# MLA meta-token path: stacked high/low latents for the value projection, and duplicated meta probabilities

A Trainium2 kernel in raw Bass, reviewed for correctness before it was run.

## The reference

~~~python
import math
import jax, jax.numpy as jnp
from jax import lax
import numpy as np
D_MODEL = 2048
BATCH = 1
SEQ = 256
DEPTH = 1
CHUNK = 64
N_META = 16
LEFT_PAD = CHUNK - N_META
Q_BLOCK = 128
MLA_HEADS = 16
Q_LORA = 512
KV_LORA = 512
QK_NOPE = 128
QK_ROPE = 64
V_HEAD = 128
MLA_WIDTH = MLA_HEADS * V_HEAD
MLA_SCALE = (QK_NOPE + QK_ROPE) ** -0.5
RET_HEADS = 8
RET_DK = 256
RET_DV = 256
RET_WIDTH = RET_HEADS * RET_DV
ROPE_BASE = 10000.0
IN_SIZES = (Q_LORA, KV_LORA, QK_ROPE, RET_HEADS * RET_DK, RET_HEADS * RET_DK, RET_WIDTH, RET_WIDTH, D_MODEL, D_MODEL)
IN_WIDTH = sum(IN_SIZES)
N_GROUPS = 4
EXPERTS_PER_GROUP = 8
N_EXPERTS = N_GROUPS * EXPERTS_PER_GROUP
TOP_K = 2
D_FF_EXPERT = 512
MOE_BLOCK = 128
ALPHA = (2.0 * DEPTH) ** 0.25
BETA = (8.0 * DEPTH) ** -0.25
LN_EPS = 1e-5
kernel_name = 'hybrid_mla_retention_hmoe_deepnorm'
def layer_norm(x, g, b):
    xf = x.astype(jnp.float32)
    mu = jnp.mean(xf, -1, keepdims=True)
    var = jnp.mean(jnp.square(xf - mu), -1, keepdims=True)
    y = (xf - mu) * lax.rsqrt(var + LN_EPS) * g.astype(jnp.float32) + b.astype(jnp.float32)
    return y.astype(x.dtype)
def rms_norm(x, g):
    xf = x.astype(jnp.float32)
    y = xf * lax.rsqrt(jnp.mean(jnp.square(xf), -1, keepdims=True) + LN_EPS) * g.astype(jnp.float32)
    return y.astype(x.dtype)
def rope_tables(pos, dim):
    inv = ROPE_BASE ** (-jnp.arange(0, dim, 2, dtype=jnp.float32) / dim)
    ang = pos.astype(jnp.float32)[:, None] * inv[None, :]
    return jnp.cos(ang), jnp.sin(ang)
def apply_rope(x, cos, sin):
    xf = x.astype(jnp.float32)
    x1, x2 = jnp.split(xf, 2, axis=-1)
    return jnp.concatenate([x1 * cos - x2 * sin, x2 * cos + x1 * sin], axis=-1).astype(x.dtype)
def split_columns(t, sizes):
    outs, start = [], 0
    for s in sizes:
        outs.append(t[..., start:start + s])
        start += s
    return outs
def mla_branch(c_q, c_kv, k_r, w_uq, w_ukv, cq_g, ckv_g, cos, sin, valid, cid):
    bn, lp, _ = c_q.shape
    q = (rms_norm(c_q, cq_g) @ w_uq).reshape(bn, lp, MLA_HEADS, QK_NOPE + QK_ROPE)
    q_nope = q[..., :QK_NOPE]
    q_rope = apply_rope(q[..., QK_NOPE:], cos[:, None, :], sin[:, None, :])
    kv = (rms_norm(c_kv, ckv_g) @ w_ukv).reshape(bn, lp, MLA_HEADS, QK_NOPE + V_HEAD)
    k_nope, v = kv[..., :QK_NOPE], kv[..., QK_NOPE:]
    k_rope = apply_rope(k_r, cos, sin)
    nb = lp // Q_BLOCK
    def to_blocks(t):
        return t.reshape(bn, nb, Q_BLOCK, *t.shape[2:]).swapaxes(0, 1)
    def attend(args):
        qn, qr, qcid = args
        s = (jnp.einsum('bqhd,bkhd->bhqk', qn, k_nope) + jnp.einsum('bqhd,bkd->bhqk', qr, k_rope)).astype(jnp.float32) * MLA_SCALE
        mask = valid[None, :] & (cid[None, :] <= qcid[:, None])
        s = jnp.where(mask[None, None], s, -1e30)
        p = jax.nn.softmax(s, axis=-1).astype(v.dtype)
        return jnp.einsum('bhqk,bkhd->bqhd', p, v)
    o = lax.map(attend, (to_blocks(q_nope), to_blocks(q_rope), cid.reshape(nb, Q_BLOCK)))
    return o.swapaxes(0, 1).reshape(bn, lp, MLA_WIDTH)
def retention_branch(q, k, v, g, gn_g, cos, sin):
    bn, lp, _ = q.shape
    q = apply_rope(q.reshape(bn, lp, RET_HEADS, RET_DK), cos[:, None, :], sin[:, None, :]).astype(jnp.float32)
    k = apply_rope(k.reshape(bn, lp, RET_HEADS, RET_DK), cos[:, None, :], sin[:, None, :]).astype(jnp.float32) * (RET_DK ** -0.5)
    v = v.reshape(bn, lp, RET_HEADS, RET_DV).astype(jnp.float32)
    log_gamma = jnp.log(1.0 - 2.0 ** (-5.0 - jnp.arange(RET_HEADS, dtype=jnp.float32)))
    j = jnp.arange(CHUNK, dtype=jnp.float32)
    diff = j[:, None] - j[None, :]
    intra = jnp.where(diff[None] >= 0, jnp.exp(jnp.maximum(diff, 0.0)[None] * log_gamma[:, None, None]), 0.0)
    xi = jnp.exp((j + 1.0)[:, None] * log_gamma[None, :])
    zeta = jnp.exp((CHUNK - 1.0 - j)[:, None] * log_gamma[None, :])
    gamma_chunk = jnp.exp(CHUNK * log_gamma)
    nc = lp // CHUNK
    def chunks(t):
        return t.reshape(bn, nc, CHUNK, RET_HEADS, t.shape[-1]).swapaxes(0, 1)
    def step(state, inp):
        qc, kc, vc = inp
        s = jnp.einsum('bnhd,bmhd->bhnm', qc, kc) * intra[None]
        o = jnp.einsum('bhnm,bmhe->bnhe', s, vc) + jnp.einsum('bnhd,bhde->bnhe', qc, state) * xi[None, :, :, None]
        state = state * gamma_chunk[None, :, None, None] + jnp.einsum('bmhd,bmhe->bhde', kc * zeta[None, :, :, None], vc)
        return state, o
    state0 = jnp.zeros((bn, RET_HEADS, RET_DK, RET_DV), jnp.float32)
    _, o = lax.scan(step, state0, (chunks(q), chunks(k), chunks(v)))
    o = o.swapaxes(0, 1).reshape(bn, lp, RET_HEADS, RET_DV)
    mu = jnp.mean(o, -1, keepdims=True)
    var = jnp.mean(jnp.square(o - mu), -1, keepdims=True)
    o = ((o - mu) * lax.rsqrt(var + LN_EPS)).reshape(bn, lp, RET_WIDTH) * gn_g.astype(jnp.float32)
    return (jax.nn.silu(g.astype(jnp.float32)) * o).astype(g.dtype)
def mixer_stage(h, w_in, w_uq, w_ukv, cq_g, ckv_g, ret_gn_g, w_pa, w_pb, w_out):
    bn, length, _ = h.shape
    lp = -(-(LEFT_PAD + length) // Q_BLOCK) * Q_BLOCK
    hp = jnp.pad(h, ((0, 0), (LEFT_PAD, lp - LEFT_PAD - length), (0, 0)))
    proj = hp @ w_in
    c_q, c_kv, k_r, rq, rk, rv, rg, ga, gb = split_columns(proj, IN_SIZES)
    idx = jnp.arange(lp)
    cid = idx // CHUNK
    valid = (idx >= LEFT_PAD) & (idx < LEFT_PAD + length)
    pos = idx - LEFT_PAD
    cos_a, sin_a = rope_tables(pos, QK_ROPE)
    cos_b, sin_b = rope_tables(pos, RET_DK)
    o_a = mla_branch(c_q, c_kv, k_r, w_uq, w_ukv, cq_g, ckv_g, cos_a, sin_a, valid, cid)
    o_b = retention_branch(rq, rk, rv, rg, ret_gn_g, cos_b, sin_b)
    sl = slice(LEFT_PAD, LEFT_PAD + length)
    merged = jax.nn.sigmoid(ga[:, sl]) * (o_a[:, sl] @ w_pa) + jax.nn.sigmoid(gb[:, sl]) * (o_b[:, sl] @ w_pb)
    return merged @ w_out
def grouped_expert_ffn(xf, e_id, w1, w3, w2):
    n_tok, d = xf.shape
    n_assign = e_id.shape[0]
    n_blocks = -(-n_assign // MOE_BLOCK) + N_EXPERTS
    cap = n_blocks * MOE_BLOCK
    order = jnp.argsort(e_id)
    e_sorted = e_id[order]
    counts = jnp.bincount(e_id, length=N_EXPERTS)
    starts = jnp.cumsum(counts) - counts
    padded = (counts + MOE_BLOCK - 1) // MOE_BLOCK * MOE_BLOCK
    p_end = jnp.cumsum(padded)
    p_start = p_end - padded
    slot_sorted = (p_start[e_sorted] + jnp.arange(n_assign) - starts[e_sorted]).astype(jnp.int32)
    slot = jnp.zeros((n_assign,), jnp.int32).at[order].set(slot_sorted)
    tok_of_slot = jnp.full((cap,), n_tok, jnp.int32).at[slot].set(jnp.arange(n_assign, dtype=jnp.int32) // TOP_K)
    x_slots = jnp.concatenate([xf, jnp.zeros((1, d), xf.dtype)], axis=0)[tok_of_slot].reshape(n_blocks, MOE_BLOCK, d)
    blk_e = jnp.minimum(jnp.searchsorted(p_end, jnp.arange(n_blocks) * MOE_BLOCK, side='right'), N_EXPERTS - 1)
    def ffn(args):
        xb, e = args
        return (jax.nn.silu(xb @ w1[e]) * (xb @ w3[e])) @ w2[e]
    y = lax.map(ffn, (x_slots, blk_e)).reshape(cap, d)
    return y[slot]
def hier_moe(h, w_group, b_group, w_expert, b_expert, w1, w3, w2):
    bn, length, d = h.shape
    n_tok = bn * length
    xf = h.reshape(n_tok, d)
    tok = jnp.arange(n_tok)
    g_logits = (xf @ w_group).astype(jnp.float32)
    g_sel = jnp.argmax(g_logits + b_group.astype(jnp.float32), axis=-1)
    g_prob = jax.nn.softmax(g_logits, axis=-1)[tok, g_sel]
    e_logits = (xf @ w_expert).astype(jnp.float32).reshape(n_tok, N_GROUPS, EXPERTS_PER_GROUP)[tok, g_sel]
    e_bias = b_expert.astype(jnp.float32).reshape(N_GROUPS, EXPERTS_PER_GROUP)[g_sel]
    _, e_local = lax.top_k(e_logits + e_bias, TOP_K)
    e_w = jax.nn.softmax(jnp.take_along_axis(e_logits, e_local, axis=-1), axis=-1) * g_prob[:, None]
    e_id = (g_sel[:, None] * EXPERTS_PER_GROUP + e_local).reshape(-1).astype(jnp.int32)
    y = grouped_expert_ffn(xf, e_id, w1, w3, w2)
    out = jnp.einsum('nkd,nk->nd', y.reshape(n_tok, TOP_K, d), e_w.astype(y.dtype))
    return out.reshape(bn, length, d)
def setup_inputs(seed: int = 0) -> dict:
    key = jax.random.key(seed)
    ks = jax.random.split(key, 24)
    f32 = jnp.float32
    def nrm(k, shape, scale):
        return jax.random.normal(k, shape, f32) * scale
    return {
        'x': nrm(ks[0], (BATCH, SEQ, D_MODEL), 1.0),
        'meta': nrm(ks[1], (N_META, D_MODEL), 1.0),
        'ln_in_g': 1.0 + nrm(ks[2], (D_MODEL,), 0.02),
        'ln_in_b': nrm(ks[3], (D_MODEL,), 0.02),
        'w_in': nrm(ks[4], (DEPTH, D_MODEL, IN_WIDTH), D_MODEL ** -0.5),
        'w_uq': nrm(ks[5], (DEPTH, Q_LORA, MLA_HEADS * (QK_NOPE + QK_ROPE)), Q_LORA ** -0.5),
        'w_ukv': nrm(ks[6], (DEPTH, KV_LORA, MLA_HEADS * (QK_NOPE + V_HEAD)), KV_LORA ** -0.5),
        'cq_g': 1.0 + nrm(ks[7], (DEPTH, Q_LORA), 0.02),
        'ckv_g': 1.0 + nrm(ks[8], (DEPTH, KV_LORA), 0.02),
        'ret_gn_g': 1.0 + nrm(ks[9], (DEPTH, RET_WIDTH), 0.02),
        'w_pa': nrm(ks[10], (DEPTH, MLA_WIDTH, D_MODEL), BETA * MLA_WIDTH ** -0.5),
        'w_pb': nrm(ks[11], (DEPTH, RET_WIDTH, D_MODEL), BETA * RET_WIDTH ** -0.5),
        'w_out': nrm(ks[12], (DEPTH, D_MODEL, D_MODEL), BETA * D_MODEL ** -0.5),
        'ln1_g': 1.0 + nrm(ks[13], (DEPTH, D_MODEL), 0.02),
        'ln1_b': nrm(ks[14], (DEPTH, D_MODEL), 0.02),
        'w_group': nrm(ks[15], (DEPTH, D_MODEL, N_GROUPS), D_MODEL ** -0.5),
        'b_group': nrm(ks[16], (DEPTH, N_GROUPS), 0.01),
        'w_expert': nrm(ks[17], (DEPTH, D_MODEL, N_EXPERTS), D_MODEL ** -0.5),
        'b_expert': nrm(ks[18], (DEPTH, N_EXPERTS), 0.01),
        'w1': nrm(ks[19], (DEPTH, N_EXPERTS, D_MODEL, D_FF_EXPERT), D_MODEL ** -0.5),
        'w3': nrm(ks[20], (DEPTH, N_EXPERTS, D_MODEL, D_FF_EXPERT), D_MODEL ** -0.5),
        'w2': nrm(ks[21], (DEPTH, N_EXPERTS, D_FF_EXPERT, D_MODEL), BETA * D_FF_EXPERT ** -0.5),
        'ln2_g': 1.0 + nrm(ks[22], (DEPTH, D_MODEL), 0.02),
        'ln2_b': nrm(ks[23], (DEPTH, D_MODEL), 0.02),
    }
def reference(x, meta, ln_in_g, ln_in_b, w_in, w_uq, w_ukv, cq_g, ckv_g, ret_gn_g, w_pa, w_pb, w_out, ln1_g, ln1_b, w_group, b_group, w_expert, b_expert, w1, w3, w2, ln2_g, ln2_b):
    bn = x.shape[0]
    h = jnp.concatenate([jnp.broadcast_to(meta[None].astype(x.dtype), (bn, N_META, D_MODEL)), x], axis=1)
    h = layer_norm(h, ln_in_g, ln_in_b)
    for l in range(DEPTH):
        mix = mixer_stage(h, w_in[l], w_uq[l], w_ukv[l], cq_g[l], ckv_g[l], ret_gn_g[l], w_pa[l], w_pb[l], w_out[l])
        h = layer_norm(ALPHA * h + mix, ln1_g[l], ln1_b[l])
        ffn = hier_moe(h, w_group[l], b_group[l], w_expert[l], b_expert[l], w1[l], w3[l], w2[l])
        h = layer_norm(ALPHA * h + ffn, ln2_g[l], ln2_b[l])
    return h[:, N_META:]
_drawn_inputs = setup_inputs
def setup_inputs(seed=0):
    import zlib
    import numpy as np
    out = dict(_drawn_inputs(seed))
    spreads = {}
    factors = {'w_uq': 2.671,
     'cq_g': 8.0,
     'ckv_g': 8.0,
     'ret_gn_g': 32.166,
     'b_expert': 16.603,
     'ln2_g': 22.495,
     'ln2_b': 22.981,
     'b_group': 40.806}
    for name, (base, spread) in spreads.items():
        noise = np.random.default_rng([zlib.crc32(name.encode()), seed]).standard_normal(out[name].shape)
        drawn = base * np.exp(spread * noise) if base else spread * noise
        out[name] = __import__('jax').numpy.asarray(drawn.astype(out[name].dtype))
    for name, factor in factors.items():
        out[name] = (out[name] * factor).astype(out[name].dtype)
    return out
~~~

## The kernel before

This version passed the check below.

Parts that the change does not touch are left out, as marked.

~~~python
from contextlib import ExitStack
import concourse.bass as bass
from concourse import mybir
F32 = mybir.dt.float32
F32R = mybir.dt.float32r
I32 = mybir.dt.int32
U32 = mybir.dt.uint32
ALU = mybir.AluOpType
ACT = mybir.ActivationFunctionType
AXX = mybir.AxisListType.X
P = 128
D_MODEL = 2048
KD = D_MODEL // P
N_META = 16
SEQ = 256
TT = SEQ // P
LT = N_META + SEQ
X0, X1 = N_META, N_META + P
EPS = 1e-5
ALPHA = 2.0 ** 0.25
H_MLA, NOPE, ROPE, VH = 16, 128, 64, 128
RANK = 512
KR = RANK // P
MLA_SCALE = (NOPE + ROPE) ** -0.5
MLA_PAIRS = H_MLA // 2
H_RET, DK = 8, 256
RET_PAIRS = H_RET // 2
C_CQ, C_CKV, C_KR = 0, 512, 1024
LAT_BANK, SS_BANK, LAT_C0 = (0, 4), (6, 5), (N_META, 0)
C_RQ = C_KR + ROPE
C_RK, C_RV, C_RG = C_RQ + 2048, C_RQ + 4096, C_RQ + 6144
C_GA, C_GB = C_RQ + 8192, C_RQ + 10240
N_GROUPS, PER_GROUP = 4, 8
N_EXP = N_GROUPS * PER_GROUP
FF = 512
KF = FF // P
SLOTS = 64
ROUNDS = SEQ // SLOTS
U = 2048
RING1 = 4
RING2 = 8
HELD = 4
N_CKV = 0
N_CQ = N_CKV + 4
N_KR = N_CQ + 4
N_KV = N_KR + 1
N_Q = N_KV + MLA_PAIRS
N_GA = N_Q + MLA_PAIRS
N_PA = N_GA + 16
N_RET = N_PA + 16
N_GB = N_RET + 16 * RET_PAIRS
N_OUT = N_GB + 32
N_UNITS = N_OUT + 16
# ... lines 54 to 68 left out
def moe_trunk(nc, ins, out):
# ... lines 70 to 78 left out
    def sem(name):
        return ctx.enter_context(nc.semaphore(name))
    with ctx:
# ... lines 82 to 88 left out
        xin = place("xin", [P, TT, D_MODEL], 133120)
        xme = place("xme", [N_META, D_MODEL], 149504)
        mrg = place("mrg", [P, TT, D_MODEL], 165888)
        cqh = place("cqh", [P, KR, LT], 165888, F32R)
        cql = place("cql", [P, KR, LT], 170240, F32R)
        ckh = place("ckh", [P, KR, LT], 174592, F32R)
        ckl = place("ckl", [P, KR, LT], 178944, F32R)
        ht_tmp = place("ht_tmp", [P, 4, LT], 32768)
        clat = place("clat", [P, 2, KR, LT], 133120)
        csq = place("csq", [P, 2, KR, LT], 141824)
        crs = place("crs", [P, 2, LT], 150528)
        krt = place("krt", [P, LT], 152704)
        krt2 = place("krt2", [P, LT], 153792)
        A0 = 32768
        KT0, KT1 = X0 + P, X1 + P
        kn = place("kn", [P, H_MLA, LT], A0)
        vm = place("vm", [P, H_MLA * VH], A0 + 17408)
        prob = place("prob", [P, 2, KT0 + KT1], A0 + 25600)
        pt = place("pt", [P, 2, 3 * P], A0 + 28928)
        SEEN = [(t, slice(64 * c, 64 * (c + 1)), KT0 * t, KT0 * t + (KT0, KT1)[t] - 64 * (1 - c))
                for t in range(TT) for c in range(2)]
        amax = place("amax", [P, 2, TT], A0 + 32000)
        asum = place("asum", [P, 2, TT], A0 + 32032)
        qn = place("qn", [P, H_MLA, SEQ], 133120)
        qro = place("qro", [P, H_MLA, SEQ], 149504)
        vx = place("vx", [P, TT, H_MLA * VH], 183296)
        ptm = place("ptm", [P, 2, SEQ], 199680)
        cos_a = place("cos_a", [P, LT], 201728)
        sin_a = place("sin_a", [P, LT], 202816)
        gate = place("gate", [P, TT, 512], 183296)
        gtmp = place("gtmp", [P, TT, 512], 187392)
        decay = place("decay", [P, H_RET, 2 * P], A0)
        decay_m = place("decay_m", [N_META, H_RET, SEQ], A0 + 8192)
        rk = place("rk", [P, 2, 2, LT], A0 + 16384)
        rq = place("rq", [P, 2, 2, SEQ], A0 + 20736)
        vt = place("vt", [P, 4, LT], A0 + 24832)
        rope_t = place("rope_t", [P, 2, 2, LT], A0 + 24832)
        R0 = 183296
# ... lines 127 to 133 left out
        K0 = 204800
        ident = place("ident", [P, P], K0)
        rot = place("rot", [P, P], K0 + 512)
        ones = place("ones", [P, P], K0 + 1024)
        cos_b = place("cos_b", [P, LT], K0 + 1536)
        sin_b = place("sin_b", [P, LT], K0 + 2624)
        kr = place("kr", [P, 2, LT], K0 + 3712)
        lngb = place("lngb", [P, 2, KD], K0 + 6336)
        lng, lnb = lngb[:, 0, :], lngb[:, 1, :]
        cg = place("cg", [P, 2, KR], K0 + 6464)
        gng = place("gng", [P, KD], K0 + 6496)
        bst = place("bst", [P, 3, 4, 6], K0 + 6560)
        mv = place("mv", [P, 3, 2], K0 + 6848)
        var = place("var", [P, 4], K0 + 6880)
        rstd = place("rstd", [P, 4], K0 + 6912)
        half = place("half", [P, 4], K0 + 6944)
        gst = place("gst", [P, TT, 6], K0 + 6976)
        gmv = place("gmv", [P, 2, TT, 2], K0 + 7040)
        marks = place("marks", [P, 8], K0 + 7808)
        gap = place("gap", [P, 1], K0 + 7072 + 512)
        grow = place("grow", [2 * KD, P], K0 + 7072)
        nmu0 = place("nmu0", [P, TT], K0 + 7776)
        negm = place("negm", [P, TT + 1], K0 + 7872)
        nmr = place("nmr", [P, TT + 1], K0 + 7904)
        rs0 = place("rs0", [P, TT], K0 + 7840)
        xr = place("xr", [P, TT, D_MODEL], 98304)
        gr = place("gr", [P, 2, D_MODEL], 114688)
        ps = ctx.enter_context(nc.psum_tensor("ps", [P, 8, 512], F32))
        s_ident = sem("s_ident")
        s_const = sem("s_const")
        s_late = sem("s_late")
        s_first = sem("s_first")
        s_wh0 = sem("s_wh0")
        s_wl0 = sem("s_wl0")
        s_x = [sem(f"s_x{t}") for t in range(TT + 1)]
        s_zero = sem("s_zero")
        s_raw = [sem(f"s_raw{i}") for i in range(RING1)]
# ... lines 171 to 176 left out
        s_xn = sem("s_xn")
        s_nmr = sem("s_nmr")
        s_xa = sem("s_xa")
        s_tab = sem("s_tab")
        s_tr = sem("s_tr")
        s_hv = sem("s_hv")
        s_hh = sem("s_hh")
        s_hl = sem("s_hl")
        s_lat = sem("s_lat")
        s_ss = sem("s_ss")
        s_sv = sem("s_sv")
        s_sq = sem("s_sq")
        s_cn = sem("s_cn")
        s_ch = sem("s_ch")
        s_cl = sem("s_cl")
        s_krc = sem("s_krc")
        s_krot = sem("s_krot")
        s_kr = sem("s_kr")
        s_gt0 = sem("s_gt0")
        s_gc0 = sem("s_gc0")
        s_gst = sem("s_gst")
        s_rd = sem("s_rd")
        s_rx = [sem(f"s_rx{j}") for j in range(4)]
        s_dve = sem("s_dve")
        s_qc = sem("s_qc")
        s_kc = sem("s_kc")
        s_vc = sem("s_vc")
        s_rotd = sem("s_rotd")
        s_qr = sem("s_qr")
        s_sc = sem("s_sc")
        s_mx = sem("s_mx")
# ... lines 208 to 230 left out
        w_pa, w_pb, w_out = ins["w_pa"][0], ins["w_pb"][0], ins["w_out"][0]
        def rows(w, u, c0, width=512):
            return w[512 * u:512 * (u + 1), bass.ds(c0, width)].rearrange("(k p) n -> p k n", p=P)
        def unit_view(t, slot, width=512):
            return t[:, slot, 0:4 * width].rearrange("p (k n) -> p k n", k=4)
        CONSTS = [(lng[:, :], ins["ln_in_g"]), (lnb[:, :], ins["ln_in_b"]), (ones[:, :], ins["ones"])]
        LATE = [(cg[:, 0, :], ins["cq_g"]), (cg[:, 1, :], ins["ckv_g"]), (rot[:, :], ins["rot"]),
                (cos_a[:, :], ins["cos_a"]), (sin_a[:, :], ins["sin_a"]), (cos_b[:, :], ins["cos_b"]),
                (sin_b[:, :], ins["sin_b"]), (gng[:, :], ins["ret_gn_g"])]
        N_CONST, N_LATE = len(CONSTS), len(LATE)
        XR = (10, 22)
        X_SPLIT = [sum(y not in XR for y in range(x)) for x in range(25)]
        PAIRS = N_EXP // 2
        SCRATCH_ROWS = 2 * SEQ
        OUTSIDE = 4 * SCRATCH_ROWS
# ... lines 246 to 301 left out
        gscr = nc.dram_tensor("gscr", (2, D_MODEL), F32).ap()
        yscr = nc.dram_tensor("yscr", (SCRATCH_ROWS, D_MODEL), F32).ap()
# ... lines 304 to 368 left out
        G_AT = (4, 6, 8, 10, 16, 18, 20, 22)
        FIRST_BANK = (7, 6, 5, 4, 3, 2, 7, 6)
        G_FIRST = (8, 9, 10, 11, 16, 18, 20, 22)
        LAST_BANK = (0, 1, 6, 7)
        def sync_experts(sp):
            def load(turn, x, src):
# ... lines 375 to 380 left out
                else:
                    if n == RING2:
                        sp.wait_ge(s_h1, TT)
                        sp.wait_ge(s_lg, 1)
                        sp.dma_start(ln2g[:, :], ins["ln2_g"].broadcast_to([P, D_MODEL])).then_inc(s_ln2, 16)
                    done(sp, turn, x - RING2)
                sp.dma_start(unit_view(raw2, slot2(x)) if len(src.shape) == 3 else raw2[:, slot2(x), :],
# ... lines 388 to 392 left out
            def down(turn, x, e):
                for c in range(KF):
                    load(turn, x + c, w2[bass.ds(e, 1), P * c:P * (c + 1), :].rearrange("a p n -> p (a n)"))
            def pair(turn, p, first=False, last=False):
                up(turn, 0 if first else -4, w1, 2 * p)
                if not first:
# ... lines 399 to 420 left out
            for t in range(TT):
                for r in range(2):
                    sp.dma_start(yrow[:, t, r, :], yscr[SEQ * r + P * t:SEQ * r + P * (t + 1), :]).then_inc(s_y[2 * t + r], 16)
            sp.dma_start(ln2b[:, :], ins["ln2_b"].broadcast_to([P, D_MODEL])).then_inc(s_ln2b, 16)
            rows_out = out[0].rearrange("(t p) d -> p t d", p=P)
            for i in range(2 * TT):
# ... lines 427 to 446 left out
        def pool_experts(pool):
            def scatter(filled, par):
                pool.wait_ge(s_h1, TT)
                pool.wait_ge(s_ye[par], filled)
                pool.indirect_dma_start(yscr[:, :], bass.IndirectOffsetOnAxis(dest[0:SLOTS, par:par + 1], 0),
                                        yall[0:SLOTS, par, :], None, bounds_check=SCRATCH_ROWS - 1,
                                        oob_is_err=False).then_inc(s_scat[par], 16)
            def pairs(first, end):
                with pool.Fori(first, end) as p:
# ... lines 456 to 465 left out
        def scalar_experts(act):
            def hi(turn, x):
# ... lines 468 to 474 left out
                nc.scalar.activation(wh2[:, x % HELD, :], raw2[:, slot2(x), :], ACT.Copy).then_inc(s_wh2, 1)
            def gathered(g, par, q, bank=None):
                act.wait_ge(s_gt, 8 * g + q + 1)
                nc.scalar.activation(xg[:, par, 2 * q:2 * q + 2, :, :],
# ... lines 479 to 492 left out
            def last_outputs(turn):
                for c in range(2):
# ... lines 495 to 499 left out
                    nc.scalar.activation(yall[0:SLOTS, 1, h].rearrange("p (b c) -> p b c", b=2), ps[0:SLOTS, b:b + 2, :],
                                         ACT.Copy, scale=wsc[0:SLOTS, 1:2]).then_inc((s_yh, s_yc)[c], 1)
            def pair(turn, par, first=False, early=None, last=False):
                for x in body(first):
                    k = step(x, first)
# ... lines 505 to 568 left out
        def vector_experts(dve, own):
# ... lines 570 to 605 left out
            G, E = N_GROUPS, N_EXP
# ... lines 607 to 632 left out
            own.after(nc.vector.tensor_scalar_add(rk_[:, :, E:E + 2], rk_[:, :, 0:2], -float(SLOTS)))
            def gather_matrix(g, col):
                need(dve, s_gt, 8 * g)
                slots = slots2[:, :].rearrange("p (a s) -> p a s", a=2).unsqueeze(1).broadcast_to([P, TT, 2, SLOTS])
# ... lines 637 to 712 left out
            def output_rest(j, par):
                dve.wait_ge(s_yc, j + 1)
                y = yall[0:SLOTS, par, :].rearrange("p (b c) -> p b c", b=4)
                nc.vector.scalar_tensor_tensor(y, ps[SLOTS:P, 2:6, :], wsc[SLOTS:P, par:par + 1], y, ALU.mult,
                                               ALU.add).then_inc(s_ye[par], 1)
            def pair(turn, p, first=False, early=None, last=False):
                for x in body(first):
                    k = step(x, first)
# ... lines 721 to 802 left out
        def tensor_experts(pe, turn_stream, logits):
# ... lines 804 to 813 left out
            nc.tensor.matmul(ps[:, 7, 0:N_EXP], ones[:, :], asg[:, 0, :], start=True, stop=False)
            nc.tensor.matmul(ps[:, 7, 0:N_EXP], before[:, :], asg[:, 1, :], start=False, stop=True).then_inc(s_rank, 1)
            def gather(g, q, *waits):
                pe.wait_ge(s_pg, g + 1)
# ... lines 818 to 859 left out
            def mix(turn, j, a, *waits):
# ... lines 861 to 873 left out
                m.then_inc(s_hm, 1)
            def pair(turn, par, first=False, early=False, last=False):
                for x in body(first):
                    k = step(x, first)
# ... lines 878 to 892 left out
                    if early and k == 8:
                        pe.wait_ge(s_mxr, 1)
                        nc.tensor.transpose(ps[0:1, 5, 0:P], rs[:, 18:19], ident[:, :]).then_inc(s_mxt, 1)
                    if k == 16 and early:
                        pe.wait_ge(s_nx, 1)
# ... lines 898 to 926 left out
                    for q in range(8):
                        if k == (G_FIRST if first else G_AT)[q] and not last:
                            gather(turn + 1, q, *([(s_hp, j if q < 2 else j + 1)] if q in (0, 1, 4, 5) else []))
            def one_round(turn, early=False):
                if not early:
                    for q in range(8):
# ... lines 933 to 968 left out
        def _(sp):
            def load(n, turn, dst, src):
                need(sp, s_wused, n - RING1 + 1 + 4 * turn if n >= RING1 or not isinstance(turn, int) or turn else 0)
                sp.dma_start(dst, src).then_inc(s_raw[n % RING1], 16)
            def job(n, turn, w, c0):
                for u in range(4):
                    load(n + u, turn, unit_view(raw1, (n + u) % RING1), rows(w, u, c0))
# ... lines 976 to 983 left out
            sp.wait_ge(s_gc0, 1)
            sp.dma_start(gscr.rearrange("a (k p) -> (a k) p", p=P), grow[:, :]).then_inc(s_gst, 16)
            job(N_CQ, 0, w_in, C_CQ)
            need(sp, s_wused, N_KR - RING1 + 1)
# ... lines 988 to 1014 left out
            sp.wait_ge(s_wused, N_GB + 28)
            sp.wait_ge(s_gst, 16)
            for j in range(4):
                c = slice(512 * j, 512 * (j + 1))
                sp.dma_start(xr[:, :, c], ins["x"][0, :, c].rearrange("(t p) n -> p t n", p=P)).then_inc(s_rx[j], 16)
                for v in range(2):
                    sp.dma_start(gr[:, v, c], gscr[v:v + 1, c].broadcast_to([P, 512])).then_inc(s_rx[j], 16)
                job(N_OUT, j, w_out, 512 * j)
            sync_experts(sp)
        @block.scalar
        def _(act):
# ... lines 1026 to 1046 left out
            def latent_hi(j, count):
                act.wait_ge(s_cn, KR * count)
                c = LAT_C0[j]
                nc.scalar.activation((cqh, ckh)[j][:, :, c:LT], csq[:, j, :, c:LT], ACT.Copy).then_inc(s_ch, 1)
            def key_copy(g):
                act.wait_ge(s_wused, N_KV + g + 1)
# ... lines 1053 to 1057 left out
                nc.scalar.activation(qro[:, 2 * g + 1, :], ps[:, b + 1, 0:SEQ], ACT.Copy).then_inc(s_qc, 1)
                nc.scalar.activation(qn[:, 2 * g:2 * g + 2, :], ps[:, b, :].rearrange("p (a q) -> p a q", a=2),
                                     ACT.Copy).then_inc(s_qc, 1)
            def softmax(h):
                act.wait_ge(s_mx, h + 1)
                need(act, s_pt, h - 1)
                for t, r, c0, c1 in SEEN:
                    e = nc.scalar.activation(prob[r, h % 2, c0:c1], ps[r, 4 + h % 2, c0:c1], ACT.Exp,
                                             bias=amax[r, h % 2, t:t + 1], scale=MLA_SCALE,
                                             accum_out=asum[r, h % 2, t:t + 1])
                e.then_inc(s_ex, 1)
            def transposed(h):
                act.wait_ge(s_pt, h + 1)
                need(act, s_pv, h - 1)
                nc.scalar.activation(pt[:, h % 2, :], ps[:, 4 + h % 2, 0:3 * P], ACT.Copy)
                nc.scalar.activation(ptm[0:N_META, h % 2, :], ps[0:N_META, 6 + h % 2, SEQ:2 * SEQ],
                                     ACT.Copy).then_inc(s_ptc, 1)
            def sigmoid_a(c):
                act.wait_ge(s_wused, N_GA + 4 * (c + 1))
                b = 2 * (c % 2)
                nc.scalar.activation(mrg[:, :, 512 * c:512 * (c + 1)], ps[:, b:b + 2, :], ACT.Sigmoid).then_inc(s_g, 1)
            act.wait_ge(s_half, 1)
            nc.scalar.activation(marks[:, 6:7], half[:, 0:1], ACT.Identity).then_inc(s_tab, 1)
            for i, (c, r, x) in enumerate(((TT, N_META, xme[:, :]), (0, P, xin[:, 0, :]))):
                act.wait_ge(s_nmr, i + 1)
                nc.scalar.activation(x, x, ACT.Identity, bias=nmr[0:r, c:c + 1], scale=rstd[0:r, c:c + 1]).then_inc(s_xa, 1)
            act.wait_ge(s_const, 16 * N_CONST)
            act.wait_ge(s_gt0, 1)
            nc.scalar.activation(grow[:, :], ps[0:2 * KD, 7, 0:P], ACT.Copy).then_inc(s_gc0, 1)
            for c in range(2):
                if c:
# ... lines 1089 to 1138 left out
            def values(g, x):
# ... lines 1140 to 1142 left out
                else:
                    nc.scalar.activation(vnm[0:N_META, :], ps[0:N_META, 6, :], ACT.Copy).then_inc(s_vn, 1)
            def ret_gate(g):
                act.wait_ge(s_wused, N_RET + 16 * (g + 1))
                nc.scalar.activation(sil[:, :, :], ps[:, 0:2, :], ACT.Sigmoid).then_inc(s_sig, 1)
            def retention(turn, first=False):
                for k in range(16):
                    hi(N_RET + k + 2, 4 * turn)
# ... lines 1151 to 1156 left out
                    if k == 15:
                        ret_gate(turn)
            def gates(turn, first=False):
                for k in range(8):
                    if first and k == 0:
# ... lines 1162 to 1189 left out
        def _(dve):
# ... lines 1191 to 1238 left out
                nc.vector.tensor_scalar(crs[:, j, c:LT], ps[:, SS_BANK[j], c:LT], 1.0 / RANK, EPS, ALU.mult,
                                        ALU.add).then_inc(s_sv, 1)
            def scale_latents(j, count):
                dve.wait_ge(s_sq, count)
                c = LAT_C0[j]
                own.after(nc.vector.reciprocal(crs[:, j, c:LT], crs[:, j, c:LT]))
                for b in range(KR):
                    nc.vector.scalar_tensor_tensor(csq[:, j, b, c:LT], clat[:, j, b, c:LT], cg[:, j, b:b + 1],
                                                   crs[:, j, c:LT], ALU.mult, ALU.mult).then_inc(s_cn, 1)
            def latent_lo(j, count):
                dve.wait_ge(s_ch, count)
                h, l = ((cqh, cql), (ckh, ckl))[j]
                c = LAT_C0[j]
                nc.vector.tensor_tensor(l[:, :, c:LT], csq[:, j, :, c:LT], h[:, :, c:LT].bitcast(F32),
                                        ALU.subtract).then_inc(s_cl, 1)
            def rotary_key():
                dve.wait_ge(s_krot, 1)
                own.after(nc.vector.tensor_tensor(krt2[:, :], ps[:, 7, 0:LT], sin_a[:, :], ALU.mult))
                own.after(nc.vector.tensor_tensor(krt[:, :], krt[:, :], cos_a[:, :], ALU.mult))
                for a in range(2):
                    r = slice(ROPE * a, ROPE * (a + 1))
                    k = nc.vector.tensor_tensor(kr[r, a, :], krt[r, :], krt2[r, :], ALU.add)
                k.then_inc(s_kr, 1)
            def value_copy(g):
                dve.wait_ge(s_wused, N_KV + g + 1)
                b, c = 4 * (g % 2), 2 * VH * g
                nc.vector.tensor_copy(vx[:, :, c:c + 2 * VH], ps[:, b + 2, :].rearrange("p (t c) -> p t c", t=TT))
                nc.vector.tensor_copy(vm[0:N_META, c:c + 2 * VH], ps[0:N_META, b + 3, 0:2 * VH]).then_inc(s_vc, 1)
            def rotary_queries(g):
                dve.wait_ge(s_rotd, g + 1)
                b = 2 * (g % 4) + 1
                raw, dst = qro[:, 2 * g + 1, :], qro[:, 2 * g, :]
                nc.vector.tensor_tensor(dst, ps[:, b, SEQ:2 * SEQ], sin_a[:, X0:LT], ALU.mult)
                own.after(nc.vector.tensor_tensor(raw, raw, cos_a[:, X0:LT], ALU.mult))
                nc.vector.tensor_tensor(dst, dst, raw, ALU.add).then_inc(s_qr, 1)
            def maxima(h):
                dve.wait_ge(s_sc, h + 1)
                need(dve, s_ex, h - 1)
                for t, r, c0, c1 in SEEN:
                    m = nc.vector.tensor_reduce(amax[r, h % 2, t:t + 1], ps[r, 4 + h % 2, c0:c1], AXX, ALU.max)
                own.after(m)
                nc.vector.tensor_scalar_mul(amax[:, h % 2, :], amax[:, h % 2, :], -MLA_SCALE).then_inc(s_mx, 1)
            def probabilities(h):
                dve.wait_ge(s_ex, h + 1)
                own.after(nc.vector.reciprocal(asum[:, h % 2, :], asum[:, h % 2, :]))
                for t, (c0, c1) in enumerate(((0, KT0), (KT0, KT0 + KT1))):
                    s = nc.vector.tensor_scalar_mul(prob[:, h % 2, c0:c1], prob[:, h % 2, c0:c1],
                                                    asum[:, h % 2, t:t + 1])
                s.then_inc(s_pn, 1)
            def store_head(h):
                dve.wait_ge(s_pv, h + 1)
                src = ps[:, 6 + h % 2, 0:SEQ]
                own.after(nc.vector.tensor_scalar_mul(oth[:, h, :], src, 1.0))
                nc.vector.tensor_tensor(otl[:, h, :], src, oth[:, h, :].bitcast(F32), ALU.subtract).then_inc(s_oa, 1)
            def merge_a(c):
                dve.wait_ge(s_wused, N_PA + 4 * (c + 1))
                dve.wait_ge(s_g, c + 2)
                b, dst = 2 * (c % 2), mrg[:, :, 512 * c:512 * (c + 1)]
                nc.vector.tensor_tensor(dst, ps[:, b:b + 2, :], dst, ALU.mult).then_inc(s_m, 1)
            for n in range(N_GA):
                if n == N_CQ + 1:
# ... lines 1300 to 1310 left out
                        split_input(b)
                if n == 2:
                    nc.vector.tensor_copy(rs0[:, :], rstd[:, 0:TT])
                    nc.vector.tensor_scalar_mul(nmu0[:, :], mv[:, 0:TT, 0], -1.0)
                    nc.vector.memset(kr[:, :, :], 0.0)
                if n == 3:
                    nc.vector.memset(ptm[:, :, :], 0.0)
                    nc.vector.memset(prob[:, :, :], 0.0)
                    own.after(nc.vector.memset(vm[:, :], 0.0))
                if n == N_CQ:
                    dve.wait_ge(s_late, 16 * N_LATE)
                if n == N_CQ + 1:
                    scale_latents(1, 1)
                if n == N_CQ + 2:
                    latent_lo(1, 1)
                if n == N_KV:
                    scale_latents(0, 2)
                if n == N_KV + 1:
                    latent_lo(0, 2)
            for i in range(H_MLA + 3):
                if i < 2:
                    rotary_queries(MLA_PAIRS - 2 + i)
                if i >= 3:
                    store_head(i - 3)
                if i < H_MLA + 2:
                    lo(N_GA + i + 2)
                if 1 <= i <= H_MLA:
                    maxima(i - 1)
                    probabilities(i - 1)
            nc.vector.memset(vnm[:, :], 0.0)
            nc.vector.memset(stm[:, :, :], 0.0).then_inc(s_zero, 1)
# ... lines 1342 to 1346 left out
            def merge_b(turn):
# ... lines 1348 to 1350 left out
                nc.vector.tensor_tensor(dst, dst, gtmp[:, :, :], ALU.add).then_inc(s_m, 1)
            def gates(turn, first=False):
                for k in range(8):
                    lo(N_GB + k + 2, 2 * turn)
                    for x in ((3,), (4, 5, 7), (8, 9), (11, 12))[k] if first and k < 4 else ():
                        ret_task(RET_PAIRS - 1, x)
                    if k == 7:
                        dve.wait_ge(s_g, 4 + turn + 2)
                        merge_b(turn)
            def rope(dst, banks, width, c0, done):
                x1, x2 = banks
                cb = cos_b[:, c0:LT].unsqueeze(1).broadcast_to([P, 2, width])
                sb_ = sin_b[:, c0:LT].unsqueeze(1).broadcast_to([P, 2, width])
                ta, tb = rope_t[:, 0, :, 0:width], rope_t[:, 1, :, 0:width]
                nc.vector.tensor_tensor(ta, x2, sb_, ALU.mult)
# ... lines 1366 to 1416 left out
            def ret_task(g, k):
# ... lines 1418 to 1426 left out
                elif k in (11, 12):
                    store_retained(g, k - 11)
            def retention(turn, first=False):
                for k in range(16):
                    lo(N_RET + k + 2, 4 * turn)
# ... lines 1432 to 1481 left out
            def router_sums():
                G = N_GROUPS + N_EXP
# ... lines 1484 to 1506 left out
        def _(pool):
            pool.dma_start(ident[:, :], ins["ident"]).then_inc(s_ident, 16)
            for dst, src in CONSTS:
                pool.dma_start(dst, src).then_inc(s_const, 16)
            pool.wait_ge(s_half, 1)
            def inverse_roots(count, c0, c1):
                pool.wait_ge(s_var, count)
                nc.gpsimd.tensor_tensor(rstd[:, c0:c1], var[:, c0:c1], half[:, c0:c1], ALU.pow).then_inc(s_rstd, 1)
            def late(c0, c1):
                for dst, src in LATE[c0:c1]:
                    pool.dma_start(dst, src).then_inc(s_late, 16)
# ... lines 1518 to 1532 left out
        def _(pe):
            def t_unit(n, turn, u, banks, c0=0, width=LT, ready=None, turned=None):
                if ready == 0:
                    pe.wait_ge(s_wl0, 1)
                else:
                    need(pe, s_wl, n + 1 + 4 * turn)
                for k in range(4):
# ... lines 1540 to 1552 left out
                    if turned is not None:
                        turn_input(turned + k)
            def n_unit(n, turn, u, bank, srcs, c0, between=None):
                sh, sl = srcs
                need(pe, s_wl, n + 1 + 4 * turn)
# ... lines 1558 to 1575 left out
            def turn_second(b):
                pe.wait_ge(s_xn, 1 if b < KD // 2 else 2)
                nc.tensor.transpose(ps[:, b % 4, X1:LT], xin[:, 1, P * b:P * (b + 1)], ident[:, :]).then_inc(s_tr, 1)
            def square_sums(j, count):
                pe.wait_ge(s_lat, count)
# ... lines 1581 to 1588 left out
            nc.tensor.transpose(ps[0:2 * KD, 7, 0:P], lngb[:, :, :].rearrange("p a k -> p (a k)"),
                                ident[:, :]).then_inc(s_gt0, 1)
            pe.wait_ge(s_xa, 2)
            for b in range(4):
# ... lines 1593 to 1601 left out
            for u in range(4):
                t_unit(N_CQ + u, 0, u, [(b, X0, True) for b in range(4)], c0=X0, width=SEQ)
                if u == 0:
                    square_sums(1, 1)
            pe.wait_ge(s_wl, N_KR + 1)
            pe.wait_ge(s_late, 16 * N_LATE)
            for k in range(KD):
                for j, (w, s) in enumerate(((wh, hth), (wh, htl), (wl, hth))):
                    m = nc.tensor.matmul(ps[:, 4, 0:LT], w[:, N_KR % RING1, P * k:P * (k + 1)], s[:, k, :],
                                         start=k == 0 and j == 0, stop=k == KD - 1 and j == 2)
# ... lines 1612 to 1615 left out
            def keys(g):
                n = N_KV + g
                pe.wait_ge(s_wl, n + 1)
                need(pe, s_kc, g - 1)
                if g == 1:
                    pe.wait_ge(s_sv, 2)
                for a in range(2):
                    for k in range(4):
                        c = 512 * k + 256 * a
                        for j, (w, s) in enumerate(((wh, ckh), (wh, ckl), (wl, ckh))):
                            nc.tensor.matmul(ps[:, 4 * (g % 2) + a, 0:LT], w[:, n % RING1, c:c + NOPE], s[:, k, :],
                                             start=k == 0 and j == 0, stop=k == 3 and j == 2)
            def values(g):
                n, bank = N_KV + g, 4 * (g % 2) + 2
                need(pe, s_vc, g - 1)
                if g == 1:
                    pe.wait_ge(s_kr, 1)
                w4 = [w[:, n % RING1, :].rearrange("p (k a c) -> p k a c", k=4, a=2) for w in (wh, wl)]
                for r, b, col, c, opens in ((P, 0, 0, X0, True), (P, 0, 2 * VH, X1, False), (N_META, 1, 0, 0, True)):
                    for k in range(4):
                        for j, (s, w) in enumerate(((ckh, w4[0]), (ckh, w4[1]), (ckl, w4[0]))):
                            m = nc.tensor.matmul(ps[0:r, bank + b, col:col + 2 * VH], s[:, k, c:c + r],
                                                 w[:, k, :, NOPE:NOPE + VH],
                                                 start=opens and k == 0 and j == 0, stop=k == 3 and j == 2,
                                                 skip_group_check=True)
                m.then_inc(s_wused, 1)
            def queries(g):
                n, bank = N_Q + g, 2 * (g % 4)
                pe.wait_ge(s_wl, n + 1)
                if g < 4:
                    pe.wait_ge(s_kc, MLA_PAIRS - 1 + g // 2)
                    pe.wait_ge(s_vc, MLA_PAIRS - 1 + g // 2)
                else:
                    pe.wait_ge(s_qc, 2 * (g - 3))
                    pe.wait_ge(s_qr, g - 3)
                for b, col, opens, part in ((0, 0, True, 0), (0, SEQ, False, 2), (1, 0, True, 1)):
                    for k in range(4):
                        c = 384 * k + P * part
                        for j, (w, s) in enumerate(((wh, cqh), (wh, cql), (wl, cqh))):
                            m = nc.tensor.matmul(ps[:, bank + b, col:col + SEQ], w[:, n % RING1, c:c + P], s[:, k, X0:LT],
                                                 start=opens and k == 0 and j == 0, stop=k == 3 and j == 2,
                                                 skip_group_check=True)
                m.then_inc(s_wused, 1)
            def rotate(g):
                pe.wait_ge(s_qc, 2 * g + 1)
                nc.tensor.matmul(ps[:, 2 * (g % 4) + 1, SEQ:2 * SEQ], rot[:, :], qro[:, 2 * g + 1, :], start=True,
                                 stop=True, skip_group_check=True).then_inc(s_rotd, 1)
            def attend(h):
                g, a = divmod(h, 2)
                pe.wait_ge(s_qc, 2 * g + 2)
                pe.wait_ge(s_qr, g + 1 if h > 1 else MLA_PAIRS - 1)
                need(pe, s_ptc, h - 1)
                for t, (c0, kt) in enumerate(((0, KT0), (KT0, KT1))):
                    q = slice(P * t, P * (t + 1))
                    o = ps[:, 4 + h % 2, c0:c0 + kt]
                    nc.tensor.matmul(o, qn[:, h, q], kn[:, h, 0:kt], start=True, stop=False, skip_group_check=True)
                    m = nc.tensor.matmul(o, qro[:, 2 * g, q], kr[:, a, 0:kt], start=False, stop=True, skip_group_check=True)
                m.then_inc(s_sc, 1)
            def turn_probs(h):
                pe.wait_ge(s_pn, h + 1)
                if h < 2:
                    pe.wait_ge(s_qr, MLA_PAIRS)
                p_ = prob[:, h % 2, :]
                nc.tensor.transpose(ps[:, 4 + h % 2, 0:P], p_[:, X0:X1], ident[:, :])
                nc.tensor.transpose(ps[:, 4 + h % 2, P:2 * P], p_[:, KT0 + X0:KT0 + X1], ident[:, :])
                nc.tensor.transpose(ps[:, 4 + h % 2, 2 * P:3 * P], p_[:, KT0 + X1:KT0 + LT], ident[:, :])
                for t in range(TT):
                    m = nc.tensor.transpose(ps[0:N_META, 6 + h % 2, SEQ + P * t:SEQ + P * (t + 1)],
                                            p_[:, KT0 * t:KT0 * t + N_META], ident[:, :])
                m.then_inc(s_pt, 1)
            def weigh(h):
                pe.wait_ge(s_ptc, h + 1)
                pe.wait_ge(s_oa, h)
                o = ps[:, 6 + h % 2, 0:SEQ]
                v = slice(VH * h, VH * (h + 1))
                nc.tensor.matmul(o, vx[:, 0, v], pt[:, h % 2, 0:SEQ], start=True, stop=False, skip_group_check=True)
                nc.tensor.matmul(o, vm[:, v], ptm[:, h % 2, :], start=False, stop=False, skip_group_check=True)
                nc.tensor.matmul(o[:, P:SEQ], vx[:, 1, v], pt[:, h % 2, SEQ:3 * P], start=False, stop=True,
                                 skip_group_check=True).then_inc(s_pv, 1)
            pe.wait_ge(s_cl, 1)
            for g in range(MLA_PAIRS):
                keys(g)
                values(g)
            pe.wait_ge(s_cl, 2)
            for g in range(MLA_PAIRS):
                queries(g)
                if g:
                    rotate(g - 1)
            for i in range(H_MLA + 2):
                if i < H_MLA:
# ... lines 1706 to 1708 left out
                    elif u == 0:
                        pe.wait_ge(s_g, c)
                    n_unit(N_GA + i, 0, u, 2 * (c % 2), (hth, htl), X0)
                else:
                    if i == H_MLA:
# ... lines 1714 to 1733 left out
            pe.wait_ge(s_m, 5)
            def gates(turn, first=False):
                def between(x):
                    if x < 13:
# ... lines 1738 to 1799 left out
            def ret_task(g, k):
# ... lines 1801 to 1808 left out
                elif k in (11, 12):
                    turn_head(g, k - 11)
            def retention(turn, first=False):
                for k in range(16):
                    u, n = k % 4, N_RET + k
# ... lines 1814 to 1880 left out
_INS = ['x', 'meta', 'ln_in_g', 'ln_in_b', 'w_in', 'w_uq', 'w_ukv', 'cq_g', 'ckv_g', 'ret_gn_g', 'w_pa', 'w_pb',
        'w_out', 'ln1_g', 'ln1_b', 'w_group', 'b_group', 'w_expert', 'b_expert', 'w1', 'w3', 'w2', 'ln2_g', 'ln2_b']
def tables(np):
# ... lines 1884 to 1891 left out
    out["cos_a"], out["sin_a"] = np.tile(c, (4, 1)), np.tile(s, (4, 1))
# ... lines 1893 to 1916 left out
    out["slots"] = np.tile(np.concatenate([slot, slot])[None], (P, 1))
    out["before"] = np.triu(np.ones((P, P), f), 1)
    out["order"] = np.tile(np.arange(N_EXP, dtype=f)[None], (P, 1))
    out["fold"] = np.concatenate([np.eye(SLOTS, dtype=f)] * 2, 0)
    return out
def kernel(**inputs):
# ... lines 1923 to 1932 left out
    for name, a in given.items():
        a = _np.ascontiguousarray(a)
        arrays[f"in_{name}_dram"] = a
        args[name] = nc.dram_tensor(f"in_{name}_dram", a.shape, _mybir.dt.from_np(a.dtype), kind="ExternalInput").ap()
    out = nc.dram_tensor("out_0_dram", (1, SEQ, D_MODEL), F32, kind="ExternalOutput").ap()
# ... lines 1938 to 1941 left out
~~~

## The change

The value projection for the 16 meta tokens used three split-precision products on a 16-column stationary operand. The change stacks the high and low halves of the meta latents side by side in one 32-column operand `ckm`, so two products per K block cover every term, and `vm` then holds the high and low contributions in rows 0–15 and 16–31. To add the two halves, the meta probabilities are written twice into `pdup`, transposed to 32 rows of `ptm`, and summed by the existing `vm`/`ptm` matmul in the attention output. The new buffers reuse space that is dead by then: `ckm` takes the place of `grow`, and `pdup` sits just past `mrg`.

~~~diff
--- before.py
+++ after.py
@@ -107,8 +107,9 @@
         pt = place("pt", [P, 2, 3 * P], A0 + 28928)
         SEEN = [(t, slice(64 * c, 64 * (c + 1)), KT0 * t, KT0 * t + (KT0, KT1)[t] - 64 * (1 - c))
                 for t in range(TT) for c in range(2)]
         amax = place("amax", [P, 2, TT], A0 + 32000)
+        pdup = place("pdup", [P, 2, TT, 2 * N_META], 182272)
         asum = place("asum", [P, 2, TT], A0 + 32032)
         qn = place("qn", [P, H_MLA, SEQ], 133120)
         qro = place("qro", [P, H_MLA, SEQ], 149504)
         vx = place("vx", [P, TT, H_MLA * VH], 183296)
@@ -151,8 +152,9 @@
         gmv = place("gmv", [P, 2, TT, 2], K0 + 7040)
         marks = place("marks", [P, 8], K0 + 7808)
         gap = place("gap", [P, 1], K0 + 7072 + 512)
         grow = place("grow", [2 * KD, P], K0 + 7072)
+        ckm = place("ckm", [P, KR, 2 * N_META], K0 + 7072, F32R)
         nmu0 = place("nmu0", [P, TT], K0 + 7776)
         negm = place("negm", [P, TT + 1], K0 + 7872)
         nmr = place("nmr", [P, TT + 1], K0 + 7904)
         rs0 = place("rs0", [P, TT], K0 + 7840)
@@ -188,8 +190,9 @@
         s_sq = sem("s_sq")
         s_cn = sem("s_cn")
         s_ch = sem("s_ch")
         s_cl = sem("s_cl")
+        s_ckm = sem("s_ckm")
         s_krc = sem("s_krc")
         s_krot = sem("s_krot")
         s_kr = sem("s_kr")
         s_gt0 = sem("s_gt0")
@@ -1069,9 +1072,9 @@
             def transposed(h):
                 act.wait_ge(s_pt, h + 1)
                 need(act, s_pv, h - 1)
                 nc.scalar.activation(pt[:, h % 2, :], ps[:, 4 + h % 2, 0:3 * P], ACT.Copy)
-                nc.scalar.activation(ptm[0:N_META, h % 2, :], ps[0:N_META, 6 + h % 2, SEQ:2 * SEQ],
+                nc.scalar.activation(ptm[0:2 * N_META, h % 2, :], ps[0:2 * N_META, 6 + h % 2, SEQ:2 * SEQ],
                                      ACT.Copy).then_inc(s_ptc, 1)
             def sigmoid_a(c):
                 act.wait_ge(s_wused, N_GA + 4 * (c + 1))
                 b = 2 * (c % 2)
@@ -1250,8 +1253,14 @@
                 h, l = ((cqh, cql), (ckh, ckl))[j]
                 c = LAT_C0[j]
                 nc.vector.tensor_tensor(l[:, :, c:LT], csq[:, j, :, c:LT], h[:, :, c:LT].bitcast(F32),
                                         ALU.subtract).then_inc(s_cl, 1)
+            def meta_latents():
+                dve.wait_ge(s_gst, 16)
+                dve.wait_ge(s_cl, 1)
+                for c, v in ((0, ckh), (N_META, ckl)):
+                    m = nc.vector.tensor_copy(ckm[:, :, c:c + N_META], v[:, :, 0:N_META].bitcast(F32))
+                m.then_inc(s_ckm, 1)
             def rotary_key():
                 dve.wait_ge(s_krot, 1)
                 own.after(nc.vector.tensor_tensor(krt2[:, :], ps[:, 7, 0:LT], sin_a[:, :], ALU.mult))
                 own.after(nc.vector.tensor_tensor(krt[:, :], krt[:, :], cos_a[:, :], ALU.mult))
@@ -1262,9 +1271,9 @@
             def value_copy(g):
                 dve.wait_ge(s_wused, N_KV + g + 1)
                 b, c = 4 * (g % 2), 2 * VH * g
                 nc.vector.tensor_copy(vx[:, :, c:c + 2 * VH], ps[:, b + 2, :].rearrange("p (t c) -> p t c", t=TT))
-                nc.vector.tensor_copy(vm[0:N_META, c:c + 2 * VH], ps[0:N_META, b + 3, 0:2 * VH]).then_inc(s_vc, 1)
+                nc.vector.tensor_copy(vm[0:2 * N_META, c:c + 2 * VH], ps[0:2 * N_META, b + 3, 0:2 * VH]).then_inc(s_vc, 1)
             def rotary_queries(g):
                 dve.wait_ge(s_rotd, g + 1)
                 b = 2 * (g % 4) + 1
                 raw, dst = qro[:, 2 * g + 1, :], qro[:, 2 * g, :]
@@ -1280,8 +1289,12 @@
                 nc.vector.tensor_scalar_mul(amax[:, h % 2, :], amax[:, h % 2, :], -MLA_SCALE).then_inc(s_mx, 1)
             def probabilities(h):
                 dve.wait_ge(s_ex, h + 1)
                 own.after(nc.vector.reciprocal(asum[:, h % 2, :], asum[:, h % 2, :]))
+                for t, c0 in enumerate((0, KT0)):
+                    nc.vector.tensor_scalar_mul(pdup[:, h % 2, t, :].rearrange("p (a c) -> p a c", a=2),
+                                                prob[:, h % 2, c0:c0 + N_META].unsqueeze(1).broadcast_to([P, 2, N_META]),
+                                                asum[:, h % 2, t:t + 1])
                 for t, (c0, c1) in enumerate(((0, KT0), (KT0, KT0 + KT1))):
                     s = nc.vector.tensor_scalar_mul(prob[:, h % 2, c0:c1], prob[:, h % 2, c0:c1],
                                                     asum[:, h % 2, t:t + 1])
                 s.then_inc(s_pn, 1)
@@ -1322,8 +1335,9 @@
                 if n == N_CQ + 1:
                     scale_latents(1, 1)
                 if n == N_CQ + 2:
                     latent_lo(1, 1)
+                    meta_latents()
                 if n == N_KV:
                     scale_latents(0, 2)
                 if n == N_KV + 1:
                     latent_lo(0, 2)
@@ -1630,15 +1644,22 @@
                 need(pe, s_vc, g - 1)
                 if g == 1:
                     pe.wait_ge(s_kr, 1)
                 w4 = [w[:, n % RING1, :].rearrange("p (k a c) -> p k a c", k=4, a=2) for w in (wh, wl)]
-                for r, b, col, c, opens in ((P, 0, 0, X0, True), (P, 0, 2 * VH, X1, False), (N_META, 1, 0, 0, True)):
+                for col, c, opens in ((0, X0, True), (2 * VH, X1, False)):
                     for k in range(4):
                         for j, (s, w) in enumerate(((ckh, w4[0]), (ckh, w4[1]), (ckl, w4[0]))):
-                            m = nc.tensor.matmul(ps[0:r, bank + b, col:col + 2 * VH], s[:, k, c:c + r],
-                                                 w[:, k, :, NOPE:NOPE + VH],
-                                                 start=opens and k == 0 and j == 0, stop=k == 3 and j == 2,
-                                                 skip_group_check=True)
+                            nc.tensor.matmul(ps[:, bank, col:col + 2 * VH], s[:, k, c:c + P],
+                                             w[:, k, :, NOPE:NOPE + VH],
+                                             start=opens and k == 0 and j == 0, stop=k == 3 and j == 2,
+                                             skip_group_check=True)
+                if g == 0:
+                    pe.wait_ge(s_ckm, 1)
+                for k in range(4):
+                    for j, w in enumerate(w4):
+                        m = nc.tensor.matmul(ps[0:2 * N_META, bank + 1, 0:2 * VH], ckm[:, k, :],
+                                             w[:, k, :, NOPE:NOPE + VH], start=k == 0 and j == 0,
+                                             stop=k == 3 and j == 1, skip_group_check=True)
                 m.then_inc(s_wused, 1)
             def queries(g):
                 n, bank = N_Q + g, 2 * (g % 4)
                 pe.wait_ge(s_wl, n + 1)
@@ -1679,10 +1700,10 @@
                 nc.tensor.transpose(ps[:, 4 + h % 2, 0:P], p_[:, X0:X1], ident[:, :])
                 nc.tensor.transpose(ps[:, 4 + h % 2, P:2 * P], p_[:, KT0 + X0:KT0 + X1], ident[:, :])
                 nc.tensor.transpose(ps[:, 4 + h % 2, 2 * P:3 * P], p_[:, KT0 + X1:KT0 + LT], ident[:, :])
                 for t in range(TT):
-                    m = nc.tensor.transpose(ps[0:N_META, 6 + h % 2, SEQ + P * t:SEQ + P * (t + 1)],
-                                            p_[:, KT0 * t:KT0 * t + N_META], ident[:, :])
+                    m = nc.tensor.transpose(ps[0:2 * N_META, 6 + h % 2, SEQ + P * t:SEQ + P * (t + 1)],
+                                            pdup[:, h % 2, t, :], ident[:, :])
                 m.then_inc(s_pt, 1)
             def weigh(h):
                 pe.wait_ge(s_ptc, h + 1)
                 pe.wait_ge(s_oa, h)
~~~

## The check

The check is the build for the chip, then a run in the instruction-level simulator with its race detector on. The run must end, and the outputs must be finite and agree with the reference within bounds. The ways it can end:

A. it passes
B. a data race: two accesses to the same memory (SBUF, PSUM or DRAM) that nothing orders, a PSUM bank conflict among them
C. a semaphore race: a wait that different increments can meet, or an increment or clear that is not ordered with a wait and can change what the wait sees
D. deadlock or hang: instructions wait on each other for ever, whether the build finds the cycle, the simulator stops, or the run times out
E. NaN or inf turns up in an output or on the way
F. wrong values: finite, but they differ from the reference by more than the check allows
G. a read of memory that was never written or still holds another tile's data, or an access out of bounds
H. the build refuses the kernel: no space, an operand or instruction that the hardware rules do not allow, or a check of the builder such as low-precision accumulation
I. the chip stops the program with an error

## The review, before the run

**`ckm` over `grow`.** `ckm` is 4·32·4 = 512 bytes at K0+7072. It ends at K0+7584, exactly where `gap` begins, and `gmv` ends at K0+7072. ScalarE writes `grow` and raises `s_gc0`. SP waits for it, issues the DMA to `gscr`, and that DMA raises `s_gst` by 16. `meta_latents` starts with `dve.wait_ge(s_gst, 16)`, so both the write and the DMA read of `grow` come before the overwrite. No other visible DMA raises `s_gst`.

**`ckm` contents.**
- `ckh` is ordered by the `s_ch` wait in `latent_lo(1, 1)`.
- `ckl` comes from the preceding DVE instruction, and `dve.wait_ge(s_cl, 1)` closes that same-engine read-after-write.
- `LAT_C0[1]` is 0, so columns 0:16 exist in both halves.
- The two copies fill columns 0:16 and 16:32 for every k. The last one raises `s_ckm`, and PE waits for it at g = 0.
- The output dtype is F32R and the sources are already rounded, so the copy loses nothing.

**Deadlock.** The `grow` DMA is issued before `job(N_CQ, ...)`, and its inputs (`s_const`, `s_gt0`) belong to the prologue. DVE waits at n = N_CQ+2. `s_ckm` needs nothing from PE beyond what `latent_lo(1, 1)` already needed.

**`pdup` address.** It covers 182272–182784. `mrg` ends at 165888+16384 = 182272, and `vx`, `gate` and `R0` begin at 183296. The only visible earlier owner is `ckl`, k = 3, columns 16–143. PE last reads `ckl` in `keys(7)`/`values(7)`. The first `pdup` write follows `s_sc` → `maxima(0)` → `s_mx` → `s_ex`, and `attend(0)` comes later in PE order. This is ordered. The left-out `place` lines could hold another tenant, but the visible layout leaves this kilobyte free.

**`pdup` reuse.** Slot h%2 is rewritten by `probabilities(h+2)`. That waits for `s_ex >= h+3`, and `softmax(h+2)` first needs `s_pt >= h+1`. `s_pt` is raised by the last `pdup` transpose of head h, so the old read is complete. PE reads `pdup` after `s_pn`, raised by a later DVE instruction in the same in-order queue, as already holds for the first `prob` multiply.

**Least trusted place.** In `probabilities`, the `pdup` multiplies read `prob[..., c0:c0+16]`, and the next instructions overwrite those columns in place with no wait between. This is write-after-read on one in-order pipeline: the later instruction cannot store before the earlier one has read. The hazard described in the Trainium skill's "VectorE: DVE Perf Modes" is read-after-write. The `asum` read-after-write is covered by `own.after`.

**PSUM.** The meta accumulation moves from 16 to 32 rows of `bank + 1`, still quadrant 0, with `start` on k = 0, j = 0. `value_copy` reads `b + 3`, the same bank, with all 32 rows written. The 32-row transposes clear the same bank × quadrant as before, ahead of `weigh(h)`. The `s_kr`, `s_vc`, `s_ptc` and `s_oa` waits are unchanged.

**Uninitialised rows.** `vm` and `ptm` are zeroed whole at n = 3. Rows 0:32 are then written and rows 32:128 stay zero, so the K = 128 matmul is clean. Meta columns of `prob` are written for all four `SEEN` entries, on every partition.

**Values.** `vm` rows 0:16 are ckh·(wh+wl) and rows 16:32 are ckl·(wh+wl). `ptm` carries the same probability in both halves, so the sum includes the old three terms plus ckl·wl. Normalisation uses the same reciprocal. The order (hi, lo) in `ckm` does not matter because both probability copies are equal.

**Build.** The [P,2,16] shapes match and the zero-step source follows `rope`. Stationary width 32 and output [32, 256] fit one bank. One semaphore is added.

Chances: A 88, B 5, C 1, D 1, E 1, F 1, G 1, H 2, I 0.

Forecast: A

## The result

The version failed with a data race.

~~~text
RaceCondition: Single-core race (core 0)
WRITE(prob_71) without proper synchronization with prior op READ(prob_71) which is DVE instruction #165, but this WRITE is only synchronized with DVE instructions through #164.
Prior Instruction I-4402 : DVE TensorScalarPtr wait:S[s_dve]>=22 out=[dt.float32@pdup_74_set:[[128, 128], [1, 32]]] in=[dt.float32@prob_71_set:[[832, 128], [0, 2], [1, 16]], dt.float32@asum_75_set:[[4, 128], [1, 1]]] op0=AluOpType.mult reverse0=False op1=AluOpType.bypass reverse1=False apply_transpose=False is_tensor_scalar_addr=False is_scalar_tensor_tensor=False is_tensor_tensor_scan=False negate_second_output=False 
Current Instruction I-4404 : DVE TensorScalarPtr out=[dt.float32@prob_71_set:[[832, 128], [1, 144]]] in=[dt.float32@prob_71_set:[[832, 128], [1, 144]], dt.float32@asum_75_set:[[4, 128], [1, 1]]] op0=AluOpType.mult reverse0=False op1=AluOpType.bypass reverse1=False apply_transpose=False is_tensor_scalar_addr=False is_scalar_tensor_tensor=False is_tensor_tensor_scan=False negate_second_output=False 
~~~

## The repair

A later version passed the same check. Against the failing version:

~~~diff
--- before.py
+++ after.py
@@ -1285,21 +1285,22 @@
                 need(dve, s_ex, h - 1)
                 for t, r, c0, c1 in SEEN:
                     m = nc.vector.tensor_reduce(amax[r, h % 2, t:t + 1], ps[r, 4 + h % 2, c0:c1], AXX, ALU.max)
                 own.after(m)
                 nc.vector.tensor_scalar_mul(amax[:, h % 2, :], amax[:, h % 2, :], -MLA_SCALE).then_inc(s_mx, 1)
             def probabilities(h):
                 dve.wait_ge(s_ex, h + 1)
                 own.after(nc.vector.reciprocal(asum[:, h % 2, :], asum[:, h % 2, :]))
                 for t, c0 in enumerate((0, KT0)):
-                    nc.vector.tensor_scalar_mul(pdup[:, h % 2, t, :].rearrange("p (a c) -> p a c", a=2),
-                                                prob[:, h % 2, c0:c0 + N_META].unsqueeze(1).broadcast_to([P, 2, N_META]),
-                                                asum[:, h % 2, t:t + 1])
+                    s = nc.vector.tensor_scalar_mul(
+                        pdup[:, h % 2, t, :].rearrange("p (a c) -> p a c", a=2),
+                        prob[:, h % 2, c0:c0 + N_META].unsqueeze(1).broadcast_to([P, 2, N_META]), asum[:, h % 2, t:t + 1])
+                own.after(s)
                 for t, (c0, c1) in enumerate(((0, KT0), (KT0, KT0 + KT1))):
                     s = nc.vector.tensor_scalar_mul(prob[:, h % 2, c0:c1], prob[:, h % 2, c0:c1],
                                                     asum[:, h % 2, t:t + 1])
                 s.then_inc(s_pn, 1)
             def store_head(h):
                 dve.wait_ge(s_pv, h + 1)
                 src = ps[:, 6 + h % 2, 0:SEQ]
                 own.after(nc.vector.tensor_scalar_mul(oth[:, h, :], src, 1.0))
                 nc.vector.tensor_tensor(otl[:, h, :], src, oth[:, h, :].bitcast(F32), ALU.subtract).then_inc(s_oa, 1)
~~~

## Why

The fault is in `probabilities(h)`, between the new loop and the old one after it. The new loop reads `prob[:, h % 2, c0:c0 + N_META]` with c0 = 0 and then KT0. The old loop multiplies `prob[:, h % 2, c0:c1]` in place over (0, KT0) and (KT0, KT0 + KT1). Nothing stands between the two loops.

The numbers are KT0 = X0 + P = 144 and KT1 = X1 + P = 272. The reads cover columns 0:16 and 144:160. The writes cover 0:144 and 144:416. Each read therefore lies wholly inside a later write by the same engine.

The tool's patterns fit this. I-4402 reads `prob` as `[[832, 128], [0, 2], [1, 16]]`: 832 is the row 2·(144+272), and the zero step is the `broadcast_to`. It writes 32 elements of `pdup`. It carries `wait:S[s_dve]>=22`, which fits the wait left by `own.after(nc.vector.reciprocal(...))`. So it is the t = 0 multiply into `pdup`, the first instruction after the reciprocal.

I-4404 writes 144 columns, so it is the t = 0 in-place multiply. By code order the unprinted I-4403 is the t = 1 multiply into `pdup`.

I-4404 has no wait of its own. The last DVE completion that DVE has waited for is the reciprocal's. That fits "only synchronized with DVE instructions through #164", with the read at #165. The detector does not count queue order on DVE as ordering, even when the earlier access is a read.

The older version was clean at this place. The `prob` ranges of its two multiplies do not overlap, and both come after the wait on the reciprocal.

In the repair, the line that matters is `own.after(s)` between the loops. `s =` on the `pdup` multiply only supplies its handle. After the first loop `s` is the t = 1 multiply, and waiting for it covers t = 0 as well, because DVE works in order. `maxima` uses the same idiom: `own.after(m)` follows four reductions and names only the last.

The passing run shows that one wait is enough. It also orders the t = 1 pair, columns 144:160 against 144:416, which the code leaves just as open; the failed run had already stopped at the first pair.

The rewrapped argument lines change nothing. `s.then_inc(s_pn, 1)` still hangs on the last in-place multiply, because `s` is assigned again there.

The repair supplies a real completion wait, so it removes the unordered pair and does not hide it from the check. Since the repair touches only this function, the passing run also shows that the rest of the change (`ckm`, the `pdup` address, the 32-row transposes) passes the check as written.

The printed patterns carry no offsets, so they do not show which head was being processed. The body of `own` is left out, so the reading of `s_dve` rests on how it is used.

## On a chip

Harm on a chip is neither shown nor likely, but it is not excluded. The Trainium skill's page "VectorE: DVE Perf Modes" measures stale data for a same-engine read-after-write with no semaphore, and says that one intervening DVE op removed it; it gives no measurement for a write by one instruction after a read by an earlier one, and here another multiply stands between each read and the write over it. If the write did overtake the read, `pdup` would hold some probabilities scaled twice by the reciprocal in `asum`.

## The review in hindsight

The review found the exact pair, called it the least trusted place, and then closed it with "This is write-after-read on one in-order pipeline: the later instruction cannot store before the earlier one has read." So it named the cause but chose A and gave B only 5.

It assumed, without checking, that issue order on DVE counts as ordering for the race detector. It also took the skill's measured read-after-write as the only same-engine hazard that the check would hold against the kernel. The question to answer was which wait orders the write after the read.

The code showed that there was none. Reads of 0:16 and 144:160 are followed by writes of 0:144 and 144:416, and the last wait is the one on the reciprocal, before both loops. The neighbouring lines pay for same-engine order explicitly, there for a read after a write: `own.after(m)` in `maxima`, and `own.after` on the reciprocal itself.

## What to carry to other kernels

When a change adds a reader of a buffer that a later instruction on the same engine rewrites in place, intersect the column ranges and look for a completion wait between the two. Here the race detector objected to a write after a read on DVE alone; order in the queue did not satisfy it. One wait on the last of two earlier in-order DVE reads was enough in the version that passed.
